# A change to a kernel

A Trainium2 kernel in Tile for eight cores. Each change is traced through the code before it is run; then its result is given, and at the end why.

## The inputs

From the reference program:

~~~python
D_MODEL = 1024
BATCH = 1
SEQ = 256
DEPTH = 1
DN_HEADS = 4
DN_HEAD_DIM = 128
DN_WIDTH = DN_HEADS * DN_HEAD_DIM
DN_CONV = 4
DN_CHUNK = 64
MB_HEADS = 8
MB_HEAD_DIM = 64
MB_WIDTH = MB_HEADS * MB_HEAD_DIM
MB_BLOCK = 256
MB_TOPK = 3
MB_QCHUNK = 32
N_BRANCH = 2
IN_COLS = 4 * DN_WIDTH + 2 * DN_HEADS + 4 * MB_WIDTH + N_BRANCH * D_MODEL
NORM_EPS = 1e-6
kernel_name = 'hybrid_deltanet_moba_gated_block'
_drawn_inputs = setup_float32
def setup_float32(seed: int = 0) -> dict:
    key = jax.random.key(0)
    ks = jax.random.split(key, 16)
    nrm = jax.random.normal
    d = D_MODEL
    dt = jnp.exp(jax.random.uniform(ks[9], (DEPTH, DN_HEADS), minval=np.log(1e-3), maxval=np.log(1e-1)))
    return {
        'x': nrm(ks[0], (BATCH, SEQ, d), jnp.float32),
        'c': nrm(ks[1], (BATCH, d), jnp.float32),
        'w_ada': nrm(ks[2], (DEPTH, d, 3 * d), jnp.float32) * (0.5 * d ** -0.5),
        'b_ada': nrm(ks[3], (DEPTH, 3 * d), jnp.float32) * 0.1,
        'g_pre': 1.0 + 0.02 * nrm(ks[4], (DEPTH, d), jnp.float32),
        'g_post': 1.0 + 0.02 * nrm(ks[5], (DEPTH, d), jnp.float32),
        'w_in': nrm(ks[6], (DEPTH, d, IN_COLS), jnp.float32) * d ** -0.5,
        'conv_w': nrm(ks[7], (DEPTH, DN_CONV, 3 * DN_WIDTH), jnp.float32) * DN_CONV ** -0.5,
        'a_log': jnp.log(jax.random.uniform(ks[8], (DEPTH, DN_HEADS), minval=1.0, maxval=16.0)),
        'dt_bias': dt + jnp.log(-jnp.expm1(-dt)),
        'dn_norm_g': 1.0 + 0.02 * nrm(ks[10], (DEPTH, DN_HEAD_DIM), jnp.float32),
        'w_proj_dn': nrm(ks[11], (DEPTH, DN_WIDTH, d), jnp.float32) * DN_WIDTH ** -0.5,
        'w_proj_mb': nrm(ks[12], (DEPTH, MB_WIDTH, d), jnp.float32) * MB_WIDTH ** -0.5,
        'w_out': nrm(ks[13], (DEPTH, d, d), jnp.float32) * d ** -0.5,
    }
def setup_float32(seed=0):
    import zlib
    import numpy as np
    out = dict(_drawn_inputs(seed))
    spreads = {}
    factors = {'g_pre': 5.577, 'g_post': 60.422, 'dn_norm_g': 27.069}
    for name, (base, spread) in spreads.items():
        noise = np.random.default_rng([zlib.crc32(name.encode()), seed]).standard_normal(out[name].shape)
        drawn = base * np.exp(spread * noise) if base else spread * noise
        out[name] = jnp.asarray(drawn.astype(out[name].dtype))
    for name, factor in factors.items():
        out[name] = (out[name] * factor).astype(out[name].dtype)
    return out
def setup_inputs():
    return {k: jnp.asarray(v).astype(jnp.bfloat16) for k, v in setup_float32(0).items()}
~~~

## The kernel

This version passes the check below.

~~~python
import math
import numpy as np
import ml_dtypes
from concourse import mybir
import concourse.bass as bass
ALL8 = ("core_a", "core_b", "hbm")
AF = mybir.ActivationFunctionType
OP = mybir.AluOpType
AX = mybir.AxisListType
ET = mybir.EngineType
BF = mybir.dt.bfloat16
F16 = mybir.dt.float16
F32 = mybir.dt.float32
EPS = 1e-6
NEG = -1e30
def input_shard_spec():
    return {"w_ada": (None, ALL8, None), "c": (None, ALL8)}
def _const_pack():
    p = np.arange(128)
    P, F = p[:, None], p[None, :]
    ident = np.eye(128)
    mi = np.where(P > F, NEG, 0.0)
    m16s = ((P // 16) == (F // 16)) & (F > P)
    moff = (P // 16) < (F // 16)
    blk = (P % 32) == (F % 32)
    sel = np.zeros((128, 2, 128))
    for b in range(2):
        for j in range(4):
            sel[2 * j + b, b, 32 * j:32 * j + 32] = 1.0
    return np.concatenate([ident, mi, m16s, moff, blk, sel.reshape(128, 256)], axis=1).astype(ml_dtypes.bfloat16)
def _core_pack():
    t = np.zeros((8, 8, 2), np.float32)
    for c in range(8):
        for tap in range(4):
            for b in range(2):
                row = b * 4 + tap
                ident_blk = (c % 2 == 1) and b == 0
                t[c, row, 0] = 0.0 if ident_blk else 1.0
                t[c, row, 1] = (1.0 if tap == 3 else 0.0) if ident_blk else 0.0
    return t
def kernel(tc, ins, outs):
    nc = tc.nc
    cpk = nc.inline_tensor(_const_pack(), name="cpk")
    cpc = nc.inline_tensor(_core_pack(), name="cpc")
    with tc.sbuf_pool(name="sb", bufs=1) as sb, tc.psum_pool(name="ps", bufs=1) as pp, \
            tc.manual_schedule(engines={ET.PE, ET.Activation, ET.DVE, ET.SP}):
        _body(tc, nc, ins, outs, cpk, cpc, sb, pp)
def _body(tc, nc, ins, outs, cpk, cpc, sb, pp):
    G = [list(range(8))]
    out = outs[0]
    V, A, PE, PL, SP = nc.vector, nc.scalar, nc.tensor, nc.gpsimd, nc.sync
    def ps(bank, shape, dt=F32):
        return pp.tile(shape, dt, name=f"ps{bank}", tag=f"ps{bank}")
    def T(shape, dt, name):
        return sb.tile(shape, dt, name=name)
    def mm(o, l, r, start=True, stop=True, **kw):
        PE.matmul(o, lhsT=l, rhs=r, start=start, stop=stop, **kw)
    def ts(o, i, s1, s2=None, op0=OP.mult, op1=None, eng=None):
        kw = {} if op1 is None else {"op1": op1}
        (eng or V).tensor_scalar(out=o, in0=i, scalar1=s1, scalar2=s2, op0=op0, **kw)
    def tt(o, a, b, op, eng=None):
        return (eng or V).tensor_tensor(out=o, in0=a, in1=b, op=op)
    stt = V.scalar_tensor_tensor
    act = A.activation
    def bcast(dst, src, stream, rearrange=None, repeat=None, **kx):
        with tc.collective(replica_groups=G, shared_outs=[dst], sems=1, stream=stream) as cc:
            kw = {"rearrange": rearrange} if rearrange else {"repeat": repeat}
            inc = cc.remote_dma_broadcast_einops(dst, src, remote_sem=cc.sems[0], **kw, **kx)
            cc.wait_inc(cc.sems[0], inc, acquire=[dst])
            return cc
    win = ins["w_in"][0]
    wz = T([128, 512], BF, "wz")
    V.memset(wz[:], 0.0)
    xt = T([128, 2, 1024], BF, "xt")
    A.preload_act_table_set("natural_log_exp_and_others")
    for t in range(2):
        SP.dma_start(out=xt[:, t, :], in_=ins["x"][0, 128 * t:128 * t + 128, :])
    cb = T([128, 7 * 128], BF, "cb")
    A.dma_start(out=cb[:, 0:256], in_=cpk[:, 0:256])
    cc_ = T([128, 1], BF, "cc_")
    A.dma_start(out=cc_[:], in_=ins["c"][0].rearrange("(p o) -> p o", o=1))
    vr = T([128, 128], BF, "vr")
    A.dma_start(out=vr[0:24, :], in_=ins["b_ada"][0].rearrange("(k p) -> k p", p=128))
    wada = T([128, 3072], BF, "wada")
    SP.dma_start(out=wada[:, 0:2048], in_=ins["w_ada"][0, :, 0:2048])
    wabs = T([128, 8], BF, "wabs")
    SP.dma_start(out=vr[24:32, :], in_=ins["g_pre"][0].rearrange("(k p) -> k p", p=128))
    psp = SP.partition_id()
    SP.dma_start(out=wabs[:], in_=win[bass.ds(psp * 128, 128), 2048:2056])
    wdn = T([128, 8, 2, 128], BF, "wdn")
    hsp = (psp // 2) * 128
    off1 = (psp % 2) * 512 + hsp + 512
    off = ((psp % 2) * 1536 + hsp, off1)
    cvr = T([8, 128], BF, "cvr")
    cpt = T([8, 2], F32, "cpt")
    ald = T([128, 2, 4], BF, "ald")
    def ldn(b, lo, hi):
        return SP.dma_start(out=wdn[:, lo:hi, b, :],
                            in_=win[128 * lo:128 * hi, bass.ds(off[b], 128)].rearrange("(k p) c -> p k c", p=128))
    ldn(1, 0, 4)
    ldn(1, 4, 8)
    SP.dma_start(out=cpt[:], in_=cpc[bass.ds(psp, 1), :, :].rearrange("o r c -> (o r) c"))
    SP.dma_start(out=cvr[0:4, :], in_=ins["conv_w"][0][:, bass.ds(hsp, 128)])
    SP.dma_start(out=cvr[4:8, :], in_=ins["conv_w"][0][:, bass.ds(off1, 128)])
    ldn(0, 0, 2)
    SP.dma_start(out=ald[:, 0, :], in_=ins["a_log"][0:1, :].to_broadcast([128, 4]))
    SP.dma_start(out=ald[:, 1, :], in_=ins["dt_bias"][0:1, :].to_broadcast([128, 4]))
    ldn(0, 2, 8)
    wmb = T([128, 8, 256], BF, "wmb")
    wmg = T([128, 8, 2, 128], BF, "wmg")
    wpm = T([64, 8, 128], BF, "wpm")
    wpd = T([128, 4, 128], BF, "wpd")
    xo = T([128, 256], BF, "xo")
    wo = T([128, 8, 1024], BF, "wo")
    def after(ld, cc):
        tc.add_manual_dep(ld.ins, (cc.last_trigger if hasattr(cc, "last_trigger") else cc).ins.name,
                          mybir.DependencyInfo(mybir.DependencyClass.Sync, mybir.DependencyReason.DATA))
    ident, mi, m16s_b, moff_b, blk_b = (cb[:, 128 * i:128 * i + 128] for i in range(5))
    selb = cb[0:8, 640:896]
    onesb = T([128, 128], BF, "onesb")
    V.memset(onesb[:], 1.0)
    meanb = T([128, 128], BF, "meanb")
    V.memset(meanb[:], 1.0 / 128)
    c1 = 128.0 * EPS
    c1h = float(np.float32(np.asarray(c1, ml_dtypes.bfloat16)))
    epsr = T([128, 2, 128], BF, "epsr")
    V.memset(epsr[:, 0, :], c1h)
    V.memset(epsr[:, 1, :], c1 - c1h)
    epst = T([128, 1], F32, "epst")
    V.memset(epst[:], EPS)
    epso = T([128, 1], F32, "epso")
    V.memset(epso[:], EPS + 128.0 * EPS * EPS)
    xp = T([128, 2, 259], BF, "xp")
    V.memset(xp[:, :, 0:3], 0.0)
    pte = PE.partition_id()
    pve = V.partition_id()
    hv = pve // 2
    ppl = PL.partition_id()
    hp = ppl // 2
    pdum = ps(7, [128, 512])
    def dummy(n, w=512):
        for _ in range(n):
            mm(pdum[:, 0:w], wz[:, 0:128], wz[:, 0:w])
    dummy(7)
    xsq = T([128, 2, 1024], BF, "xsq")
    xsa = T([128, 2], F32, "xsa")
    xsd = T([128, 2], F32, "xsd")
    xss = T([128, 2], F32, "xss")
    for t in range(2):
        act(xsq[:, t, 0:512], xt[:, t, 0:512], AF.Square, accum_out=xsa[:, t:t + 1])
        stt(xsq[:, t, 512:1024], xt[:, t, 512:1024], 1.0, xt[:, t, 512:1024], OP.mult, OP.mult,
            accum_out=xsd[:, t:t + 1])
    tt(xss[:], xsa[:], xsd[:], OP.add)
    ec = T([128, 1], F32, "ec")
    lc = T([128, 1], F32, "lc")
    sc_ = T([128, 1], F32, "sc_")
    cs = T([128, 1], BF, "cs")
    xln = T([128, 2], F32, "xln")
    xr_ = T([128, 2], F32, "xr_")
    act(ec[:], cc_[:], AF.Exp, scale=-1.0)
    act(lc[:], ec[:], AF.Ln, bias=1.0)
    act(xln[:], xss[:], AF.Ln, bias=epst[:], scale=1.0 / 1024)
    act(sc_[:], lc[:], AF.Exp, scale=-1.0)
    act(xr_[:], xln[:], AF.Exp, scale=-0.5)
    act(cs[:], cc_[:], AF.Copy, scale=sc_[:, 0:1])
    dgr = T([128, 2, 128], BF, "dgr")
    for t in range(2):
        ts(dgr[:, t, :], ident, xr_[:, t:t + 1])
    ident16 = T([128, 128], F16, "ident16")
    PL.tensor_copy(ident16[:], ident)
    trif = T([128, 128], F32, "trif")
    ts(trif[:], mi, -1.0, op0=OP.is_gt, eng=PL)
    ntri = T([128, 128], F32, "ntri")
    ts(ntri[:], mi, -1.0, -1.0, OP.is_gt, OP.mult, eng=PL)
    suf = T([128, 128], F32, "suf")
    ts(suf[:], mi, -1.0, op0=OP.is_lt, eng=PL)
    wabx = T([128, 8, 8], BF, "wabx")
    bcast(wabx[:], wabs[:], "wab", repeat="R p f -> S p R f")
    pa = ps(6, [128, 16])
    xnT = T([128, 8, 256], BF, "xnT")
    def ada(lo, hi):
        for b in range(lo, hi):
            mm(pa[:, b:b + 1], wada[:, 128 * b:128 * b + 128], cs[:])
    def xtr(k2):
        px = ps(k2, [128, 2, 256])
        for kk in range(2):
            for t in range(2):
                k = 2 * k2 + kk
                mm(px[:, kk, 128 * t:128 * t + 128], xt[:, t, 128 * k:128 * k + 128], dgr[:, t, :])
        if k2 % 2 == 0:
            A.copy(xnT[:, 2 * k2:2 * k2 + 2, :], px[:])
        else:
            V.tensor_copy(xnT[:, 2 * k2:2 * k2 + 2, :], px[:])
    ada(0, 16)
    mine = T([128, 16], F32, "mine")
    V.tensor_copy(mine[:], pa[:])
    every = T([128, 9, 16], F32, "every")
    cce0 = bcast(every[:, 0:8, :], mine[:], "e0", repeat="R p f -> S p R f")
    SP.dma_start(out=cb[:, 256:512], in_=cpk[:, 256:512])
    SP.dma_start(out=wmb[:], in_=win[:, bass.ds(psp * 256 + 2056, 256)].rearrange("(k p) c -> p k c", p=128))
    SP.dma_start(out=cb[:, 512:896], in_=cpk[:, 512:896])
    SP.dma_start(out=wada[:, 2048:3072], in_=ins["w_ada"][0, :, 2048:3072])
    SP.dma_start(out=vr[32:40, :], in_=ins["g_post"][0].rearrange("(k p) -> k p", p=128))
    SP.dma_start(out=vr[40:41, :], in_=ins["dn_norm_g"][0:1, :])
    for b in (1, 0):
        for h in range(2):
            SP.dma_start(out=wmg[:, 4 * h:4 * h + 4, b, :],
                         in_=win[512 * h:512 * h + 512, bass.ds(psp * 128 + 4104 + 1024 * b, 128)].rearrange(
                             "(k p) c -> p k c", p=128))
    pvr = ps(4, [128, 48], BF)
    PE.transpose(pvr[:, 0:32], vr[0:32, :], ident[0:32, 0:32])
    vec = T([128, 40], F32, "vec")
    V.tensor_copy(vec[:, 0:32], pvr[:, 0:32])
    V.tensor_copy(every[:, 8, 0:8], vec[:, 0:8])
    ts(every[:, 8, 8:16], vec[:, 8:16], 1.0, op0=OP.add)
    for k2 in range(3):
        xtr(k2)
    px3 = [ps(3, [128, 256]), ps(5, [128, 256])]
    for kk in range(2):
        for t in range(2):
            mm(px3[kk][:, 128 * t:128 * t + 128], xt[:, t, 128 * (6 + kk):128 * (7 + kk)], dgr[:, t, :])
    for kk in range(2):
        A.copy(xnT[:, 6 + kk, :], px3[kk][:])
    dummy(2)
    cw = T([8, 128], BF, "cw")
    ts(cw[:], cvr[:], cpt[:, 0:1], cpt[:, 1:2], OP.mult, OP.add, eng=PL)
    pcw = ps(4, [128, 8], BF)
    cwc = T([128, 8], F32, "cwc")
    dg = T([128, 8, 128], BF, "dg")
    PE.transpose(pcw[:], cw[:], ident[0:8, 0:8])
    dummy(1)
    A.copy(cwc[:], pcw[:])
    for b in (1, 0):
        tt(dg[:, 4 * b:4 * b + 4, :], ident.unsqueeze(1).to_broadcast([128, 4, 128]),
           cwc[:, 4 * b:4 * b + 4].unsqueeze(2).to_broadcast([128, 4, 128]), OP.mult, eng=PL)
    wown = T([128, 8, 2], BF, "wown")
    ts(wown[:, :, 0:1], wabx[:, :, bass.ds(hv, 1)], -1.0)
    V.tensor_copy(wown[:, :, 1:2], wabx[:, :, bass.ds(hv + 4, 1)])
    mod = T([128, 16], F32, "mod")
    V.tensor_reduce(mod[:], every[:].rearrange("p r f -> p f r"), axis=AX.X, op=OP.add)
    Asc = T([128, 8], F32, "Asc")
    tt(Asc[:], mod[:, 8:16], vec[:, 24:32], OP.mult)
    hT = T([128, 8, 256], BF, "hT")
    for k in (1, 4, 7):
        act(hT[:, k, :], xnT[:, k, :], AF.Identity, scale=Asc[:, k:k + 1], bias=mod[:, k:k + 1])
    al1 = T([128, 4], F32, "al1")
    ea = T([128, 1], F32, "ea")
    nea = T([128, 1], F32, "nea")
    wsc = T([128, 8, 2], BF, "wsc")
    modb = T([128, 8], BF, "modb")
    for k in (0, 2, 3, 5, 6):
        ts(hT[:, k, :], xnT[:, k, :], Asc[:, k:k + 1], mod[:, k:k + 1], OP.mult, OP.add)
        if k == 0:
            tt(wsc[:], wown[:], Asc[:].unsqueeze(2).to_broadcast([128, 8, 2]), OP.mult)
            V.tensor_copy(modb[:], mod[:, 0:8])
    PL.tensor_copy(al1[:, 0:1], ald[:, 0, bass.ds(hp, 1)])
    for t in range(2):
        PL.tensor_copy(al1[:, 2 + t:3 + t], ald[:, 1, bass.ds(hp, 1)])
    pdn = [ps(1, [128, 256]), ps(0, [128, 256])]
    pab = ps(6, [128, 2, 2])
    def proj(b, k):
        mm(pdn[b][:], wdn[:, k, b, :], hT[:, k, :], start=(k == 0), stop=(k == 7))
    for k in (0, 1):
        proj(1, k)
    mm(pab[:].rearrange("p t x -> p (t x)"), wz[:, 0:128], wz[:, 0:4], stop=False)
    for k in range(8):
        for t in range(2):
            mm(pab[:, t, :], xnT[:, k, 128 * t:128 * t + 128], wsc[:, k, :], start=False, stop=False)
    for k in range(8):
        mm(pab[:], modb[:, k:k + 1].to_broadcast([128, 128]), wown[:, k, :].unsqueeze(1).to_broadcast([128, 2, 2]),
           start=False, stop=(k == 7))
    for b, k in ((0, 0), (1, 2), (0, 1), (1, 3), (0, 2), (1, 4), (0, 3), (1, 5), (1, 6), (1, 7), (0, 4), (0, 5)):
        proj(b, k)
    act(ea[:], al1[:, 0:1], AF.Exp)
    xa = T([128, 2], F32, "xa")
    tt(xa[:], pab[:, :, 1], al1[:, 2:4], OP.add)
    bl = T([128, 2], F32, "bl")
    ts(bl[:], pab[:, :, 0], 80.0, op0=OP.min)
    xab = T([128, 2], F32, "xab")
    stt(xab[:], xa[:], -1.0, xa[:], OP.mult, OP.max)
    ts(nea[:], ea[:], -1.0)
    xe = T([128, 2], F32, "xe")
    act(xe[:], xab[:], AF.Exp, scale=-1.0)
    A.copy(xp[:, 1, 3:259], pdn[1][:])
    xl = T([128, 2], F32, "xl")
    act(xl[:], xe[:], AF.Ln, bias=1.0)
    spl = T([128, 2], F32, "spl")
    stt(spl[:], xa[:], 0.0, xl[:], OP.max, OP.add)
    gm = T([128, 2], F32, "gm")
    ts(gm[:], spl[:], nea[:, 0:1])
    eb = T([128, 2], F32, "eb")
    eb1 = T([128, 2], F32, "eb1")
    act(eb[:], bl[:], AF.Exp)
    pmb = [None, None]
    def mbproj(b, lo, hi):
        if lo == 0:
            pmb[b] = ps(2 + b, [128, 256])
        for k in range(lo, hi):
            mm(pmb[b][:], wmb[:, k, 128 * b:128 * b + 128], hT[:, k, :], start=(k == 0), stop=(k == 7))
    pcv = [None, None]
    def conv(b):
        pcv[b] = ps(4 if b else 6, [128, 256])
        for tap in range(4):
            mm(pcv[b][:], dg[:, 4 * b + tap, :], xp[:, b, tap:tap + 256], start=(tap == 0), stop=(tap == 3))
    pC = ps(0, [128, 4])
    pR0 = ps(5, [128, 128])
    pR1 = ps(6, [128, 2, 128])
    conv(1)
    proj(0, 6)
    proj(0, 7)
    mbproj(0, 0, 6)
    mm(pC[:, 0:2], ntri[:], gm[:])
    mm(pC[:, 2:3], suf[:], gm[:, 0:1])
    mm(pR0[:], gm[:, 0:1].to_broadcast([128, 128]), trif[:], stop=False)
    mm(pR0[:], ident, mi, start=False)
    mm(pR1[:, 1, :], gm[:, 1:2].to_broadcast([128, 128]), trif[:], stop=False)
    mm(pR1[:, 1, :], ident, mi, start=False)
    mm(pR1[:, 0, :], gm[:, 1:2].to_broadcast([128, 128]), trif[:])
    y = T([128, 2, 256], BF, "y")
    se = [T([128, 256], F32, f"se{b}") for b in range(2)]
    sl = [T([128, 256], F32, f"sl{b}") for b in range(2)]
    sg = [T([128, 256], F32, f"sg{b}") for b in range(2)]
    E0 = T([128, 256], F16, "E0")
    E1 = T([128, 128], F16, "E1")
    bcol = T([128, 3], F32, "bcol")
    mbs = T([64, 8, 256], BF, "mbs")
    EY = T([128, 2, 128], F16, "EY")
    EN = T([128, 2, 128], F16, "EN")
    ts(eb1[:], eb[:], 1.0, op0=OP.add)
    V.tensor_copy(xp[:, 0, 3:259], pdn[0][:])
    V.tensor_copy(bcol[:], pC[:, 0:3])
    act(se[1][:], pcv[1][:], AF.Exp, scale=-1.0)
    act(sl[1][:], se[1][:], AF.Ln, bias=1.0)
    act(sg[1][:], sl[1][:], AF.Exp, scale=-1.0)
    act(E0[:, 0:128], pR0[:], AF.Exp, bias=bcol[:, 0:1])
    act(E1[:], pR1[:, 1, :], AF.Exp, bias=bcol[:, 1:2])
    act(E0[:, 128:256], pR1[:, 0, :], AF.Exp, bias=bcol[:, 2:3])
    sqk = T([128, 256], BF, "sqk")
    y1i = tt(y[:, 1, :], pcv[1][:], sg[1][:], OP.mult)
    vx = T([128, 8 * 256], BF, "vx")
    ccvx = bcast(vx[:].rearrange("p (r f) -> p r f", r=8), y[:, 1, :], "vx", repeat="R p f -> S p R f")
    ld = SP.dma_start(out=wpm[:], in_=ins["w_proj_mb"][0][:, bass.ds(psp * 128, 128)].rearrange("(k p) c -> p k c", p=64))
    after(ld, y1i)
    SP.dma_start(out=wpd[:], in_=ins["w_proj_dn"][0][:, bass.ds(psp * 128, 128)].rearrange("(k p) c -> p k c", p=128))
    for j in range(4):
        SP.dma_start(out=xo[32 * j:32 * j + 32, :], in_=ins["x"][0, bass.ds(psp * 32, 32), 256 * j:256 * j + 256])
    tt(sqk[:], y[:, 1, :], y[:, 1, :], OP.mult)
    tt(EN[:, 0, :], E0[:, 0:128], moff_b, OP.mult, eng=PL)
    tt(EN[:, 1, :], E1[:], moff_b, OP.mult, eng=PL)
    pss = ps(0, [128, 2])
    pKk = ps(7, [128, 384])
    mm(pKk[:, 0:256], y[:, 1, 0:128], y[:, 1, :])
    mm(pKk[:, 256:384], y[:, 1, 128:256], y[:, 1, 128:256])
    for t in range(2):
        mm(pss[:, t:t + 1], sqk[:, 128 * t:128 * t + 128], onesb[:, 0:1])
    mbproj(0, 6, 8)
    mbproj(1, 0, 8)
    den = T([128, 2], F32, "den")
    stt(den[:], pss[:], EPS, eb1[:], OP.add, OP.mult)
    sj = T([128, 2], F32, "sj")
    V.reciprocal(sj[:], den[:])
    Y = T([128, 2, 128], F16, "Y")
    NT = T([128, 2, 128], F16, "NT")
    dblk = (pKk[:, 0:128], pKk[:, 256:384])
    for t in range(2):
        tt(EY[:, t, :], (E0[:, 0:128], E1[:])[t], m16s_b, OP.mult)
        stt(Y[:, t, :], dblk[t], sj[:, t:t + 1], EY[:, t, :], OP.mult, OP.mult)
    A.copy(mbs[:, 0, :], pmb[0][0:64, :])
    A.copy(mbs[:, 1, :], pmb[0][64:128, :])
    PL.tensor_copy(mbs[:, 4:6, :], mbs[:, 0:2, :])
    A.copy(mbs[:, 2, :], pmb[1][0:64, :])
    mb3 = A.copy(mbs[:, 3, :], pmb[1][64:128, :])
    PL.tensor_copy(mbs[:, 6:8, :], mbs[:, 2:4, :])
    mbx = T([64, 8 * 256], BF, "mbx")
    zx = T([128, 8 * 256], BF, "zx")
    ccmb = bcast(mbx[:].rearrange("p (r f) -> p r f", r=8), mbs[:], "mb", rearrange="R p S f -> S p R f")
    pfil = [None]
    def fil(n):
        for _ in range(n):
            mm(pfil[0][:], wz[:, 0:128], wz[:, 0:256])
    def pair(name):
        return T([128, 2, 128], F16, name)
    def pp2(bank, dt=F32):
        return ps(bank, [128, 2, 128], dt)
    def mm2(p, l, r, start=True, stop=True):
        for t in range(2):
            mm(p[:, t, :], l[:, t, :], r[:, t, :], start=start, stop=stop)
    pmg = {}
    gtl = {}
    def merge(b, lo, hi):
        if lo == 0:
            pmg[b] = ps(mgbank[b], [128, 256])
        for k in range(lo, hi):
            mm(pmg[b][:], wmg[:, k, b, :], hT[:, k, :], start=(k == 0), stop=(k == 7))
    mgbank = {1: 3, 0: 1}
    mgbank[0] = 6
    N = pair("N")
    A21 = T([128, 128], F16, "A21")
    Q0 = T([128, 256], F16, "Q0")
    Q1 = T([128, 128], F16, "Q1")
    pX = pp2(4, F16)
    for t in range(2):
        PE.transpose(pX[:, t, :], Y[:, t, :], ident16[:])
    pag = ps(6, [128, 8])
    for b in range(8):
        mm(pag[:, b:b + 1], wada[:, 2048 + 128 * b:2048 + 128 * b + 128], cs[:])
    mine2 = T([128, 8], F32, "mine2")
    every2 = T([128, 8, 8], F32, "every2")
    X = pair("X")
    A.copy(X[:], pX[:])
    Gt = pair("Gt0")
    tt(Gt[:], ident16[:].unsqueeze(1).to_broadcast([128, 2, 128]), Y[:], OP.subtract)
    A.copy(mine2[:], pag[:])
    bcast(every2[:], mine2[:], "e1", repeat="R p f -> S p R f")
    pa1, pa2 = pp2(5), pp2(1)
    mm2(pa1, Y, X)
    mm2(pa2, X, Y)
    X2, Y2 = pair("X2"), pair("Y2")
    A.copy(X2[:], pa1[:])
    V.tensor_copy(Y2[:], pa2[:])
    conv(0)
    stt(NT[:, 0, :], dblk[0], sj[:, 0:1], EN[:, 0, :], OP.mult, OP.mult)
    lnk = T([128, 2], F32, "lnk")
    act(lnk[:], pss[:], AF.Ln, bias=epst[:])
    pG = pp2(5)
    mm2(pG, X2, Gt)
    pa1, pa2 = pp2(4), pp2(1)
    mm2(pa1, Y2, X2)
    mm2(pa2, X2, Y2)
    X4, Y4, Gt1 = pair("X4"), pair("Y4"), pair("Gt1")
    tt(Gt1[:], pG[:], Gt[:], OP.add)
    A.copy(X4[:], pa1[:])
    V.tensor_copy(Y4[:], pa2[:])
    act(se[0][:], pcv[0][:], AF.Exp, scale=-1.0)
    stt(NT[:, 1, :], dblk[1], sj[:, 1:2], EN[:, 1, :], OP.mult, OP.mult)
    vsc = T([128, 2], F32, "vsc")
    act(vsc[:], lnk[:], AF.Exp, scale=0.5)
    merge(1, 0, 2)
    pG = pp2(5)
    mm2(pG, X4, Gt1)
    pa1 = pp2(4)
    mm2(pa1, Y4, X4)
    pN = pp2(2, F16)
    for t in range(2):
        PE.transpose(pN[:, t, :], NT[:, t, :], ident16[:])
    X8, Gt2 = pair("X8"), pair("Gt2")
    tt(Gt2[:], pG[:], Gt1[:], OP.add)
    A.copy(X8[:], pa1[:])
    A.copy(N[:], pN[:])
    act(sl[0][:], se[0][:], AF.Ln, bias=1.0)
    stt(A21[:], pKk[:, 128:256], sj[:, 0:1], E0[:, 128:256], OP.mult, OP.mult)
    act(sg[0][:], sl[0][:], AF.Exp, scale=-1.0)
    merge(1, 2, 4)
    pG = pp2(5)
    mm2(pG, X8, Gt2)
    Gt3 = pair("Gt3")
    tt(Gt3[:], pG[:], Gt2[:], OP.add)
    ot = ((pte // 2) * 2 + 1) * 256
    otv = ((ppl // 2) * 2 + 1) * 256
    pV = pp2(2)
    for t in range(2):
        mm(pV[:, t, :], vx[:, bass.ds(ot + 128 * t, 128)], ident)
    Vb = T([128, 2, 128], BF, "Vb")
    for t in range(2):
        act(Vb[:, t, :], pV[:, t, :], AF.Copy, scale=vsc[:, t:t + 1])
    mo = (pte // 4) * 256
    pS = ps(0, [128, 384])
    mm(pS[:, 0:128], mbx[:, bass.ds(mo, 128)], mbx[:, bass.ds(mo + 512, 128)], stop=False)
    mm(pS[:, 0:128], mi, ident, start=False)
    mm(pS[:, 128:384], mbx[:, bass.ds(mo + 128, 128)], mbx[:, bass.ds(mo + 512, 256)], stop=False)
    mm(pS[:, 256:384], mi, ident, start=False)
    mx = T([128, 2], F32, "mx")
    nmx = T([128, 2], F32, "nmx")
    tt(y[:, 0, :], pcv[0][:], sg[0][:], OP.mult)
    cczx = bcast(zx[:].rearrange("p (r f) -> p r f", r=8), y[:, 0, :], "zx", repeat="R p f -> S p R f")
    for h in range(8):
        ld = SP.dma_start(out=wo[:, h, :], in_=ins["w_out"][0, 128 * h:128 * h + 128, :])
        if h == 0:
            after(ld, mb3)
    mzs = T([64, 256], BF, "mzs")
    PL.tensor_copy(mzs[:], mbx[:, bass.ds((ppl // 4) * 256 + 6 * 256, 256)])
    me, ml, ms2 = T([64, 256], F32, "me"), T([64, 256], F32, "ml"), T([64, 256], F32, "ms2")
    pF, pFt, pZ = pp2(4), pp2(1), pp2(5)
    mm2(pFt, N, Gt3)
    mm2(pF, Gt3, N)
    mm(pZ[:, 1, :], Gt3[:, 1, :], ident16[:])
    mm(pZ[:, 0, :], Gt3[:, 0, :], Vb[:, 0, :])
    pvn = ps(2, [128, 2, 64])
    for t in range(2):
        mm(pvn[:, t, :], mbx[:, bass.ds(mo + 4 * 256 + 128 * t, 128)], ident[0:64, 0:64])
    merge(1, 4, 7)
    F1, Ft1 = pair("F1"), pair("Ft1")
    ZK = T([128, 2, 128], BF, "ZK0")
    V.tensor_copy(Ft1[:], pFt[:])
    A.copy(F1[:], pF[:])
    V.tensor_copy(ZK[:], pZ[:])
    V.tensor_reduce(mx[:, 0:1], pS[:, 0:128], axis=AX.X, op=OP.max)
    vn = T([128, 2, 64], BF, "vn")
    A.copy(vn[:], pvn[:])
    act(me[:], mzs[:], AF.Exp, scale=-1.0)
    pZ, pF, pFt = pp2(5), pp2(4), pp2(1)
    mm2(pFt, F1, Ft1)
    mm2(pF, Ft1, F1)
    mm2(pZ, Ft1, ZK)
    pKq = ps(7, [128, 384])
    mm(pKq[:, 0:256], y[:, 1, 0:128], y[:, 0, :])
    mm(pKq[:, 256:384], y[:, 1, 128:256], y[:, 0, 128:256])
    merge(1, 7, 8)
    pgv = ps(2, [128, 16], BF)
    PE.transpose(pgv[:, 0:9], vr[32:41, :], ident[32:41, 32:41])
    merge(0, 0, 1)
    F2, Ft2 = pair("F2"), pair("Ft2")
    ZK1 = T([128, 2, 128], BF, "ZK1")
    V.tensor_copy(Ft2[:], pFt[:])
    A.copy(F2[:], pF[:])
    V.tensor_reduce(mx[:, 1:2], pS[:, 128:384], axis=AX.X, op=OP.max)
    ts(nmx[:], mx[:], -0.125)
    tt(ZK1[:], ZK[:], pZ[:], OP.subtract)
    P = T([128, 3, 128], BF, "P")
    sm = T([128, 2], F32, "sm")
    rs = T([128, 2], F32, "rs")
    gv = T([128, 16], F32, "gv")
    A.copy(gv[:, 0:9], pgv[:, 0:9])
    act(P[:, 0, :], pS[:, 0:128], AF.Exp, bias=nmx[:, 0:1], scale=0.125, accum_out=sm[:, 0:1])
    pZ, pFt = pp2(5), pp2(1)
    mm2(pFt, F2, Ft2)
    mm2(pZ, Ft2, ZK1)
    merge(0, 1, 4)
    Ft4 = pair("Ft4")
    ZK2 = T([128, 2, 128], BF, "ZK2")
    A.copy(Ft4[:], pFt[:])
    stt(Q1[:], pKq[:, 256:384], sj[:, 1:2], E1[:], OP.mult, OP.mult)
    tt(ZK2[:], ZK1[:], pZ[:], OP.add)
    act(P[:, 1:3, :].rearrange("p a f -> p (a f)"), pS[:, 128:384], AF.Exp, bias=nmx[:, 1:2], scale=0.125,
        accum_out=sm[:, 1:2])
    stt(Q0[:], pKq[:, 0:256], sj[:, 0:1], E0[:], OP.mult, OP.mult)
    act(ml[:], me[:], AF.Ln, bias=1.0)
    zz = T([128, 256], F32, "zz")
    ts(zz[:], zx[:, bass.ds(otv, 256)], gv[:, 8:9], eng=PL)
    sqq = T([128, 256], BF, "sqq")
    act(sqq[:], y[:, 0, :], AF.Square)
    pZ = pp2(5)
    mm2(pZ, Ft4, ZK2)
    ZK3 = T([128, 2, 128], BF, "ZK3")
    tt(ZK3[:], ZK2[:], pZ[:], OP.add)
    act(ms2[:], ml[:], AF.Exp, scale=-1.0)
    msz = T([64, 256], F32, "msz")
    tt(msz[:], ms2[:], mzs[:], OP.mult, eng=PL)
    V.reciprocal(rs[:], sm[:])
    ts(P[:, 0, :], P[:, 0, :], rs[:, 0:1])
    ts(P[:, 1:3, :], P[:, 1:3, :], rs[:, 1:2])
    merge(0, 4, 7)
    pM = [ps(0, [128, 128]), ps(5, [128, 128])]
    for i in range(2):
        mm(pM[0][:], epsr[:, i, :], sqq[:, 0:128], start=(i == 0), stop=False)
    identf = T([128, 128], F32, "identf")
    PL.tensor_copy(identf[:], ident)
    selff = T([8, 256], F32, "selff")
    PL.tensor_copy(selff[:], selb)
    blkf = T([128, 128], F32, "blkf")
    PL.tensor_copy(blkf[:], blk_b)
    pR2, pP = ps(4, [128, 128]), ps(7, [128, 128])
    mm(pR2[:], A21[:], ZK3[:, 0, :])
    mm(pP[:], ZK3[:, 1, :], Q1[:])
    pO = [ps(1, [128, 128]), ps(3, [128, 128])]
    mm(pO[0][:], ZK3[:, 0, :], Q0[:, 0:128])
    pPT = ps(2, [128, 3, 128], BF)
    for i in range(3):
        PE.transpose(pPT[:, i, :], P[:, i, :], ident)
    R2 = T([128, 128], BF, "R2")
    P22 = T([128, 128], BF, "P22")
    osq, poz, oln, orr, od, odx = [], [], [], [], [], []
    for t in range(2):
        osq.append(T([128, 128], BF, f"osq{t}"))
        poz.append(T([128, 128], F32, f"poz{t}"))
        oln.append(T([128, 128], F32, f"oln{t}"))
        orr.append(T([128, 128], F32, f"orr{t}"))
        od.append(T([128, 128], BF, f"od{t}"))
        odx.append(T([128, 8, 128], BF, f"odx{t}"))
    ge = {b: T([128, 256], F32, f"ge{b}") for b in range(2)}
    gl = {b: T([128, 256], F32, f"gl{b}") for b in range(2)}
    gates = {b: T([128, 256], F32, f"gg{b}") for b in range(2)}
    act(ge[1][:], pmg[1][:], AF.Exp, scale=-1.0)
    A.copy(P22[:], pP[:])
    tt(R2[:], Vb[:, 1, :], pR2[:], OP.subtract)
    act(osq[0][:], pO[0][:], AF.Square)
    PT = T([128, 384], BF, "PT")
    V.tensor_copy(PT[:], pPT[:].rearrange("p a b -> p (a b)"))
    mm(pO[1][:], ZK3[:, 0, :], Q0[:, 128:256], stop=False)
    mm(pO[1][:], R2[:], P22[:], start=False)
    mm(pM[0][:], meanb[:], osq[0][:], start=False)
    for i in range(2):
        mm(pM[1][:], epsr[:, i, :], sqq[:, 128:256], start=(i == 0), stop=False)
    tt(poz[0][:], pO[0][:], zz[:, 0:128], OP.mult)
    act(osq[1][:], pO[1][:], AF.Square)
    pOm = ps(4, [64, 256])
    mm(pOm[:], vn[:, 0, :], PT[:, 0:256], stop=False)
    mm(pOm[:, 128:256], vn[:, 1, :], PT[:, 256:384], start=False)
    mm(pM[1][:], meanb[:], osq[1][:], start=False)
    merge(0, 7, 8)
    om = T([64, 256], BF, "om")
    omx = T([64, 8, 256], BF, "omx")
    tt(om[:], pOm[:], msz[:], OP.mult)
    bcast(omx[:], om[:], "om", repeat="R p f -> S p R f")
    for t in range(2):
        act(oln[t][:], pM[t][:], AF.Ln, bias=epso[:])
        act(orr[t][:], oln[t][:], AF.Exp, scale=-0.5)
        if t == 1:
            tt(poz[1][:], pO[1][:], zz[:, 128:256], OP.mult)
        tt(od[t][:], poz[t][:], orr[t][:], OP.mult)
        bcast(odx[t][:], od[t][:], f"od{t}", repeat="R p f -> S p R f")
    red2 = T([128, 8], F32, "red2")
    gtf = T([128, 8], F32, "gtf")
    gpc = T([128, 8], F32, "gpc")
    gpT = T([8, 128], F32, "gpT")
    GP = T([128, 256], F32, "GP")
    V.tensor_reduce(red2[:], every2[:].rearrange("p r f -> p f r"), axis=AX.X, op=OP.add)
    tt(gtf[:], red2[:], vec[:, 16:24], OP.add)
    tt(gpc[:], gv[:, 0:8], gtf[:], OP.mult)
    pgt = ps(2, [8, 128])
    pd0 = ps(0, [128, 512])
    def tdum(n):
        for _ in range(n):
            mm(pd0[:], wz[:, 0:128], wz[:])
    tdum(1)
    PE.transpose(pgt[:], gpc[:], identf[:])
    V.tensor_copy(gpT[:], pgt[:])
    pGP = ps(2, [128, 2, 128])
    for b in range(2):
        mm(pGP[:, b, :], selff[:, 128 * b:128 * b + 128], gpT[:])
    tdum(2)
    act(gl[1][:], ge[1][:], AF.Ln, bias=1.0)
    act(ge[0][:], pmg[0][:], AF.Exp, scale=-1.0)
    act(gates[1][:], gl[1][:], AF.Exp, scale=-1.0)
    act(gl[0][:], ge[0][:], AF.Ln, bias=1.0)
    act(gates[0][:], gl[0][:], AF.Exp, scale=-1.0)
    A.copy(GP[:], pGP[:].rearrange("p b f -> p (b f)"))
    gdn, gmb = gates[0], gates[1]
    sl_ = (slice(0, 128), slice(128, 256))
    t1 = T([128, 256], BF, "t1")
    t2 = T([128, 256], BF, "t2")
    mmx = T([128, 8, 32], BF, "mmx")
    pYm = ps(4, [128, 256])
    for k in range(8):
        mm(pYm[:], wpm[:, k, :], omx[:, k, :], start=(k == 0), stop=(k == 7))
    tt(t1[:], pYm[:], gmb[:], OP.mult)
    pYd = [ps(1, [128, 128]), ps(7, [128, 128])]
    for t in range(2):
        for h in range(4):
            mm(pYd[t][:], wpd[:, h, :], odx[t][:, 2 * h, :], start=(h == 0), stop=(h == 3))
        tt(t2[:, sl_[t]], pYd[t][:], gdn[:, sl_[t]], OP.mult)
        tt(mmx[:].rearrange("p s r -> p (s r)")[:, sl_[t]], t1[:, sl_[t]], t2[:, sl_[t]], OP.add)
    tdum(3)
    mxr = T([128, 8, 32], BF, "mxr")
    bcast(mxr[:], mmx[:], "mx", rearrange="R p S r -> S p R r")
    pWo = ps(3, [128, 256])
    for k in range(8):
        for j2 in range(4):
            mm(pWo[32 * j2:32 * j2 + 32, :], mxr[:, k, :], wo[:, k, 256 * j2:256 * j2 + 256],
               start=(k == 0), stop=(k == 7), tile_position=(0, 32 * j2))
    fsq = T([128, 256], BF, "fsq")
    fss = T([128, 1], F32, "fss")
    act(fsq[:], pWo[:], AF.Square, accum_out=fss[:])
    pfs = ps(5, [128, 1])
    mm(pfs[:], blkf[:], fss[:])
    fln = T([128, 1], F32, "fln")
    act(fln[:], pfs[:], AF.Ln, bias=epst[:], scale=1.0 / 1024)
    fr = T([128, 1], F32, "fr")
    act(fr[:], fln[:], AF.Exp, scale=-0.5)
    gf = T([128, 256], F32, "gf")
    tt(gf[:], pWo[:], GP[:], OP.mult)
    fo = T([128, 256], BF, "fo")
    stt(fo[:], gf[:], fr[:], xo[:], OP.mult, OP.add)
    fin = T([32, 8, 4, 256], BF, "fin")
    bcast(fin[:], fo[:], "fo", repeat="R (j r) f -> S r R j f", sizes={"j": 4})
    SP.dma_start(out=out[0].rearrange("(s r) f -> r s f", s=8), in_=fin[:].rearrange("r s j f -> r s (j f)"))
~~~

## The check

Each version is built for the chip and then run in the instruction-level simulator with its race detector on. The run must end, and the outputs must be finite and agree with the reference within bounds. A version can fail by a data race, a semaphore race, a deadlock, NaN or inf, wrong values, a read of memory that it has not written, or a refusal by the build. The simulator fills memory that was never written with NaN and refuses most reads of bytes that still belong to an earlier tile. Tile gives a tile its slot at its first write; tiles of one tag take their slots in the order in which the code first writes them, while other ready work may be reordered; a deadlock over slots is found when the kernel is built.

## Change 1, to the kernel above

~~~diff
--- before.py
+++ after.py
@@ -102,10 +102,7 @@
     SP.dma_start(out=cpt[:], in_=cpc[bass.ds(psp, 1), :, :].rearrange("o r c -> (o r) c"))
     SP.dma_start(out=cvr[0:4, :], in_=ins["conv_w"][0][:, bass.ds(hsp, 128)])
     SP.dma_start(out=cvr[4:8, :], in_=ins["conv_w"][0][:, bass.ds(off1, 128)])
-    ldn(0, 0, 2)
-    SP.dma_start(out=ald[:, 0, :], in_=ins["a_log"][0:1, :].to_broadcast([128, 4]))
-    SP.dma_start(out=ald[:, 1, :], in_=ins["dt_bias"][0:1, :].to_broadcast([128, 4]))
-    ldn(0, 2, 8)
+    ldn(0, 0, 8)
     wmb = T([128, 8, 256], BF, "wmb")
     wmg = T([128, 8, 2, 128], BF, "wmg")
     wpm = T([64, 8, 128], BF, "wpm")
@@ -163,6 +160,9 @@
     act(sc_[:], lc[:], AF.Exp, scale=-1.0)
     act(xr_[:], xln[:], AF.Exp, scale=-0.5)
     act(cs[:], cc_[:], AF.Copy, scale=sc_[:, 0:1])
+    A.dma_start(out=ald[:, 0, :], in_=ins["a_log"][0:1, :].to_broadcast([128, 4]))
+    A.dma_start(out=ald[:, 1, :], in_=ins["dt_bias"][0:1, :].to_broadcast([128, 4]))
+    A.dma_start(out=cb[:, 256:512], in_=cpk[:, 256:512])
     dgr = T([128, 2, 128], BF, "dgr")
     for t in range(2):
         ts(dgr[:, t, :], ident, xr_[:, t:t + 1])
@@ -196,7 +196,6 @@
     V.tensor_copy(mine[:], pa[:])
     every = T([128, 9, 16], F32, "every")
     cce0 = bcast(every[:, 0:8, :], mine[:], "e0", repeat="R p f -> S p R f")
-    SP.dma_start(out=cb[:, 256:512], in_=cpk[:, 256:512])
     SP.dma_start(out=wmb[:], in_=win[:, bass.ds(psp * 256 + 2056, 256)].rearrange("(k p) c -> p k c", p=128))
     SP.dma_start(out=cb[:, 512:896], in_=cpk[:, 512:896])
     SP.dma_start(out=wada[:, 2048:3072], in_=ins["w_ada"][0, :, 2048:3072])
@@ -229,10 +228,10 @@
     dg = T([128, 8, 128], BF, "dg")
     PE.transpose(pcw[:], cw[:], ident[0:8, 0:8])
     dummy(1)
-    A.copy(cwc[:], pcw[:])
-    for b in (1, 0):
-        tt(dg[:, 4 * b:4 * b + 4, :], ident.unsqueeze(1).to_broadcast([128, 4, 128]),
-           cwc[:, 4 * b:4 * b + 4].unsqueeze(2).to_broadcast([128, 4, 128]), OP.mult, eng=PL)
+    al1 = T([128, 4], F32, "al1")
+    PL.tensor_copy(al1[:, 0:1], ald[:, 0, bass.ds(hp, 1)])
+    for t in range(2):
+        PL.tensor_copy(al1[:, 2 + t:3 + t], ald[:, 1, bass.ds(hp, 1)])
     wown = T([128, 8, 2], BF, "wown")
     ts(wown[:, :, 0:1], wabx[:, :, bass.ds(hv, 1)], -1.0)
     V.tensor_copy(wown[:, :, 1:2], wabx[:, :, bass.ds(hv + 4, 1)])
@@ -242,8 +241,9 @@
     tt(Asc[:], mod[:, 8:16], vec[:, 24:32], OP.mult)
     hT = T([128, 8, 256], BF, "hT")
     for k in (1, 4, 7):
+        if k == 4:
+            A.copy(cwc[:], pcw[:])
         act(hT[:, k, :], xnT[:, k, :], AF.Identity, scale=Asc[:, k:k + 1], bias=mod[:, k:k + 1])
-    al1 = T([128, 4], F32, "al1")
     ea = T([128, 1], F32, "ea")
     nea = T([128, 1], F32, "nea")
     wsc = T([128, 8, 2], BF, "wsc")
@@ -253,24 +253,30 @@
         if k == 0:
             tt(wsc[:], wown[:], Asc[:].unsqueeze(2).to_broadcast([128, 8, 2]), OP.mult)
             V.tensor_copy(modb[:], mod[:, 0:8])
-    PL.tensor_copy(al1[:, 0:1], ald[:, 0, bass.ds(hp, 1)])
-    for t in range(2):
-        PL.tensor_copy(al1[:, 2 + t:3 + t], ald[:, 1, bass.ds(hp, 1)])
+    for b in (1, 0):
+        tt(dg[:, 4 * b:4 * b + 4, :], ident.unsqueeze(1).to_broadcast([128, 4, 128]),
+           cwc[:, 4 * b:4 * b + 4].unsqueeze(2).to_broadcast([128, 4, 128]), OP.mult, eng=PL)
     pdn = [ps(1, [128, 256]), ps(0, [128, 256])]
     pab = ps(6, [128, 2, 2])
+    ordk = (0, 2, 3, 1, 5, 4, 6, 7)
     def proj(b, k):
-        mm(pdn[b][:], wdn[:, k, b, :], hT[:, k, :], start=(k == 0), stop=(k == 7))
-    for k in (0, 1):
-        proj(1, k)
+        mm(pdn[b][:], wdn[:, k, b, :], hT[:, k, :], start=(k == ordk[0]), stop=(k == ordk[-1]))
+    proj(1, 0)
     mm(pab[:].rearrange("p t x -> p (t x)"), wz[:, 0:128], wz[:, 0:4], stop=False)
     for k in range(8):
         for t in range(2):
             mm(pab[:, t, :], xnT[:, k, 128 * t:128 * t + 128], wsc[:, k, :], start=False, stop=False)
+    for k in (2, 3):
+        proj(1, k)
     for k in range(8):
         mm(pab[:], modb[:, k:k + 1].to_broadcast([128, 128]), wown[:, k, :].unsqueeze(1).to_broadcast([128, 2, 2]),
            start=False, stop=(k == 7))
-    for b, k in ((0, 0), (1, 2), (0, 1), (1, 3), (0, 2), (1, 4), (0, 3), (1, 5), (1, 6), (1, 7), (0, 4), (0, 5)):
-        proj(b, k)
+    for k in (1, 5, 4, 6):
+        proj(1, k)
+    proj(0, 0)
+    proj(1, 7)
+    for k in (2, 3, 1):
+        proj(0, k)
     act(ea[:], al1[:, 0:1], AF.Exp)
     xa = T([128, 2], F32, "xa")
     tt(xa[:], pab[:, :, 1], al1[:, 2:4], OP.add)
@@ -280,8 +286,8 @@
     stt(xab[:], xa[:], -1.0, xa[:], OP.mult, OP.max)
     ts(nea[:], ea[:], -1.0)
     xe = T([128, 2], F32, "xe")
+    A.copy(xp[:, 1, 3:259], pdn[1][:])
     act(xe[:], xab[:], AF.Exp, scale=-1.0)
-    A.copy(xp[:, 1, 3:259], pdn[1][:])
     xl = T([128, 2], F32, "xl")
     act(xl[:], xe[:], AF.Ln, bias=1.0)
     spl = T([128, 2], F32, "spl")
@@ -306,9 +312,8 @@
     pR0 = ps(5, [128, 128])
     pR1 = ps(6, [128, 2, 128])
     conv(1)
-    proj(0, 6)
-    proj(0, 7)
-    mbproj(0, 0, 6)
+    for k in (5, 4, 6, 7):
+        proj(0, k)
     mm(pC[:, 0:2], ntri[:], gm[:])
     mm(pC[:, 2:3], suf[:], gm[:, 0:1])
     mm(pR0[:], gm[:, 0:1].to_broadcast([128, 128]), trif[:], stop=False)
@@ -316,6 +321,7 @@
     mm(pR1[:, 1, :], gm[:, 1:2].to_broadcast([128, 128]), trif[:], stop=False)
     mm(pR1[:, 1, :], ident, mi, start=False)
     mm(pR1[:, 0, :], gm[:, 1:2].to_broadcast([128, 128]), trif[:])
+    mbproj(0, 0, 5)
     y = T([128, 2, 256], BF, "y")
     se = [T([128, 256], F32, f"se{b}") for b in range(2)]
     sl = [T([128, 256], F32, f"sl{b}") for b in range(2)]
@@ -353,7 +359,7 @@
     mm(pKk[:, 256:384], y[:, 1, 128:256], y[:, 1, 128:256])
     for t in range(2):
         mm(pss[:, t:t + 1], sqk[:, 128 * t:128 * t + 128], onesb[:, 0:1])
-    mbproj(0, 6, 8)
+    mbproj(0, 5, 8)
     mbproj(1, 0, 8)
     den = T([128, 2], F32, "den")
     stt(den[:], pss[:], EPS, eb1[:], OP.add, OP.mult)
@@ -464,19 +470,19 @@
     for t in range(2):
         act(Vb[:, t, :], pV[:, t, :], AF.Copy, scale=vsc[:, t:t + 1])
     mo = (pte // 4) * 256
-    pS = ps(0, [128, 384])
-    mm(pS[:, 0:128], mbx[:, bass.ds(mo, 128)], mbx[:, bass.ds(mo + 512, 128)], stop=False)
-    mm(pS[:, 0:128], mi, ident, start=False)
-    mm(pS[:, 128:384], mbx[:, bass.ds(mo + 128, 128)], mbx[:, bass.ds(mo + 512, 256)], stop=False)
-    mm(pS[:, 256:384], mi, ident, start=False)
     mx = T([128, 2], F32, "mx")
     nmx = T([128, 2], F32, "nmx")
-    tt(y[:, 0, :], pcv[0][:], sg[0][:], OP.mult)
+    y0i = tt(y[:, 0, :], pcv[0][:], sg[0][:], OP.mult)
     cczx = bcast(zx[:].rearrange("p (r f) -> p r f", r=8), y[:, 0, :], "zx", repeat="R p f -> S p R f")
-    for h in range(8):
+    def ldo(h, dep=None):
         ld = SP.dma_start(out=wo[:, h, :], in_=ins["w_out"][0, 128 * h:128 * h + 128, :])
-        if h == 0:
-            after(ld, mb3)
+        if dep is not None:
+            after(ld, dep)
+    ldo(0, mb3)
+    ldo(1)
+    ldo(2, y0i)
+    ldo(3)
+    ldo(4)
     mzs = T([64, 256], BF, "mzs")
     PL.tensor_copy(mzs[:], mbx[:, bass.ds((ppl // 4) * 256 + 6 * 256, 256)])
     me, ml, ms2 = T([64, 256], F32, "me"), T([64, 256], F32, "ml"), T([64, 256], F32, "ms2")
@@ -485,10 +491,15 @@
     mm2(pF, Gt3, N)
     mm(pZ[:, 1, :], Gt3[:, 1, :], ident16[:])
     mm(pZ[:, 0, :], Gt3[:, 0, :], Vb[:, 0, :])
+    pS = ps(0, [128, 384])
+    mm(pS[:, 0:128], mbx[:, bass.ds(mo, 128)], mbx[:, bass.ds(mo + 512, 128)], stop=False)
+    mm(pS[:, 0:128], mi, ident, start=False)
+    mm(pS[:, 128:384], mbx[:, bass.ds(mo + 128, 128)], mbx[:, bass.ds(mo + 512, 256)], stop=False)
+    mm(pS[:, 256:384], mi, ident, start=False)
     pvn = ps(2, [128, 2, 64])
     for t in range(2):
         mm(pvn[:, t, :], mbx[:, bass.ds(mo + 4 * 256 + 128 * t, 128)], ident[0:64, 0:64])
-    merge(1, 4, 7)
+    merge(1, 4, 5)
     F1, Ft1 = pair("F1"), pair("Ft1")
     ZK = T([128, 2, 128], BF, "ZK0")
     V.tensor_copy(Ft1[:], pFt[:])
@@ -505,35 +516,35 @@
     pKq = ps(7, [128, 384])
     mm(pKq[:, 0:256], y[:, 1, 0:128], y[:, 0, :])
     mm(pKq[:, 256:384], y[:, 1, 128:256], y[:, 0, 128:256])
-    merge(1, 7, 8)
     pgv = ps(2, [128, 16], BF)
     PE.transpose(pgv[:, 0:9], vr[32:41, :], ident[32:41, 32:41])
-    merge(0, 0, 1)
+    merge(1, 5, 6)
     F2, Ft2 = pair("F2"), pair("Ft2")
     ZK1 = T([128, 2, 128], BF, "ZK1")
     V.tensor_copy(Ft2[:], pFt[:])
     A.copy(F2[:], pF[:])
+    tt(ZK1[:], ZK[:], pZ[:], OP.subtract)
     V.tensor_reduce(mx[:, 1:2], pS[:, 128:384], axis=AX.X, op=OP.max)
     ts(nmx[:], mx[:], -0.125)
-    tt(ZK1[:], ZK[:], pZ[:], OP.subtract)
     P = T([128, 3, 128], BF, "P")
     sm = T([128, 2], F32, "sm")
     rs = T([128, 2], F32, "rs")
     gv = T([128, 16], F32, "gv")
     A.copy(gv[:, 0:9], pgv[:, 0:9])
-    act(P[:, 0, :], pS[:, 0:128], AF.Exp, bias=nmx[:, 0:1], scale=0.125, accum_out=sm[:, 0:1])
     pZ, pFt = pp2(5), pp2(1)
     mm2(pFt, F2, Ft2)
     mm2(pZ, Ft2, ZK1)
-    merge(0, 1, 4)
+    merge(1, 6, 8)
+    merge(0, 0, 2)
     Ft4 = pair("Ft4")
     ZK2 = T([128, 2, 128], BF, "ZK2")
     A.copy(Ft4[:], pFt[:])
-    stt(Q1[:], pKq[:, 256:384], sj[:, 1:2], E1[:], OP.mult, OP.mult)
+    act(P[:, 0, :], pS[:, 0:128], AF.Exp, bias=nmx[:, 0:1], scale=0.125, accum_out=sm[:, 0:1])
     tt(ZK2[:], ZK1[:], pZ[:], OP.add)
     act(P[:, 1:3, :].rearrange("p a f -> p (a f)"), pS[:, 128:384], AF.Exp, bias=nmx[:, 1:2], scale=0.125,
         accum_out=sm[:, 1:2])
     stt(Q0[:], pKq[:, 0:256], sj[:, 0:1], E0[:], OP.mult, OP.mult)
+    V.reciprocal(rs[:], sm[:])
     act(ml[:], me[:], AF.Ln, bias=1.0)
     zz = T([128, 256], F32, "zz")
     ts(zz[:], zx[:, bass.ds(otv, 256)], gv[:, 8:9], eng=PL)
@@ -546,10 +557,9 @@
     act(ms2[:], ml[:], AF.Exp, scale=-1.0)
     msz = T([64, 256], F32, "msz")
     tt(msz[:], ms2[:], mzs[:], OP.mult, eng=PL)
-    V.reciprocal(rs[:], sm[:])
+    stt(Q1[:], pKq[:, 256:384], sj[:, 1:2], E1[:], OP.mult, OP.mult)
     ts(P[:, 0, :], P[:, 0, :], rs[:, 0:1])
-    ts(P[:, 1:3, :], P[:, 1:3, :], rs[:, 1:2])
-    merge(0, 4, 7)
+    merge(0, 2, 5)
     pM = [ps(0, [128, 128]), ps(5, [128, 128])]
     for i in range(2):
         mm(pM[0][:], epsr[:, i, :], sqq[:, 0:128], start=(i == 0), stop=False)
@@ -580,9 +590,9 @@
     ge = {b: T([128, 256], F32, f"ge{b}") for b in range(2)}
     gl = {b: T([128, 256], F32, f"gl{b}") for b in range(2)}
     gates = {b: T([128, 256], F32, f"gg{b}") for b in range(2)}
-    act(ge[1][:], pmg[1][:], AF.Exp, scale=-1.0)
     A.copy(P22[:], pP[:])
     tt(R2[:], Vb[:, 1, :], pR2[:], OP.subtract)
+    ts(P[:, 1:3, :], P[:, 1:3, :], rs[:, 1:2])
     act(osq[0][:], pO[0][:], AF.Square)
     PT = T([128, 384], BF, "PT")
     V.tensor_copy(PT[:], pPT[:].rearrange("p a b -> p (a b)"))
@@ -597,7 +607,7 @@
     mm(pOm[:], vn[:, 0, :], PT[:, 0:256], stop=False)
     mm(pOm[:, 128:256], vn[:, 1, :], PT[:, 256:384], start=False)
     mm(pM[1][:], meanb[:], osq[1][:], start=False)
-    merge(0, 7, 8)
+    merge(0, 5, 8)
     om = T([64, 256], BF, "om")
     omx = T([64, 8, 256], BF, "omx")
     tt(om[:], pOm[:], msz[:], OP.mult)
@@ -607,8 +617,11 @@
         act(orr[t][:], oln[t][:], AF.Exp, scale=-0.5)
         if t == 1:
             tt(poz[1][:], pO[1][:], zz[:, 128:256], OP.mult)
-        tt(od[t][:], poz[t][:], orr[t][:], OP.mult)
+        odi = tt(od[t][:], poz[t][:], orr[t][:], OP.mult)
         bcast(odx[t][:], od[t][:], f"od{t}", repeat="R p f -> S p R f")
+    ldo(5, odi)
+    ldo(6)
+    ldo(7)
     red2 = T([128, 8], F32, "red2")
     gtf = T([128, 8], F32, "gtf")
     gpc = T([128, 8], F32, "gpc")
@@ -622,19 +635,13 @@
     def tdum(n):
         for _ in range(n):
             mm(pd0[:], wz[:, 0:128], wz[:])
-    tdum(1)
-    PE.transpose(pgt[:], gpc[:], identf[:])
-    V.tensor_copy(gpT[:], pgt[:])
-    pGP = ps(2, [128, 2, 128])
-    for b in range(2):
-        mm(pGP[:, b, :], selff[:, 128 * b:128 * b + 128], gpT[:])
-    tdum(2)
+    tdum(4)
+    act(ge[1][:], pmg[1][:], AF.Exp, scale=-1.0)
     act(gl[1][:], ge[1][:], AF.Ln, bias=1.0)
     act(ge[0][:], pmg[0][:], AF.Exp, scale=-1.0)
     act(gates[1][:], gl[1][:], AF.Exp, scale=-1.0)
     act(gl[0][:], ge[0][:], AF.Ln, bias=1.0)
     act(gates[0][:], gl[0][:], AF.Exp, scale=-1.0)
-    A.copy(GP[:], pGP[:].rearrange("p b f -> p (b f)"))
     gdn, gmb = gates[0], gates[1]
     sl_ = (slice(0, 128), slice(128, 256))
     t1 = T([128, 256], BF, "t1")
@@ -650,9 +657,15 @@
             mm(pYd[t][:], wpd[:, h, :], odx[t][:, 2 * h, :], start=(h == 0), stop=(h == 3))
         tt(t2[:, sl_[t]], pYd[t][:], gdn[:, sl_[t]], OP.mult)
         tt(mmx[:].rearrange("p s r -> p (s r)")[:, sl_[t]], t1[:, sl_[t]], t2[:, sl_[t]], OP.add)
-    tdum(3)
     mxr = T([128, 8, 32], BF, "mxr")
     bcast(mxr[:], mmx[:], "mx", rearrange="R p S r -> S p R r")
+    PE.transpose(pgt[:], gpc[:], identf[:])
+    V.tensor_copy(gpT[:], pgt[:])
+    pGP = ps(2, [128, 2, 128])
+    for b in range(2):
+        mm(pGP[:, b, :], selff[:, 128 * b:128 * b + 128], gpT[:])
+    A.copy(GP[:], pGP[:].rearrange("p b f -> p (b f)"))
+    tdum(2)
     pWo = ps(3, [128, 256])
     for k in range(8):
         for j2 in range(4):
~~~

### Trace

1. The diff, hunk by hunk.
 - The ald loads leave SP and go to the Activation queue with cb[:, 256:512]; ldn(0, 0, 8) becomes one load.
 - The al1 copies go ahead of the dg products on Pool, and the cwc copy sits between the hT writes for k=1 and k=4.
 - proj order becomes ordk = (0,2,3,1,5,4,6,7), on banks 1 and 0; pab stays on bank 6.
 - The xp copy and xe swap places; mbproj(0) splits at 5 (bank 2).
 - pS (bank 0) moves behind pF/pFt/pZ; the wo loads become ldo with new dependencies.
 - merge(1) splits into 0-2, 2-4, 4-5, 5-6, 6-8 (bank 3); merge(0) into 0-2, 2-5, 5-8 (bank 6).
 - ZK1, the exp of P[:, 0, :], rs and Q1 change places on DVE and Activation.
 - `ts(P[:, 1:3, :] ...)` moves behind the R2 line.
 - `act(ge[1][:], pmg[1][:] ...)` moves from before P22 to after tdum(4).
 - The pgt/pGP block (bank 2) moves behind the mx broadcast; the tdum counts change.

2. Early loads. Is ald written before al1 reads it? Both A.dma_start lines precede the al1 copies in the code, and `al1[:, 0:1], ald[:, 0, ...]` is a tracked read. `ald` and `cb` are allocated earlier. cb[:, 256:512] holds m16s_b and moff_b, whose first readers are EN and EY, far later. The DMA operands are plain, same-dtype copies, which the Trainium skill's DMA page allows from the Activation queue. Closed.

3. cwc and dg. pcw is written by the transpose on bank 4; its copy now comes after hT[:,1]. The next bank 4 tile is pcv[1] in conv(1), which reads dg, which reads cwc, so the copy precedes it on every path. On Activation the copy waits for the transpose, whose input cw comes from Pool ahead of the al1 copies in the code, and stands behind hT[:,1], which waits for Asc and mod; neither needs cwc or dg. No loop.

4. proj flags. Taking b=1: k=0 with start, then 2,3, then 1,5,4,6, then 7 with stop. That is eight, each once. For b=0: 0, then 2,3,1, then 5,4,6,7 behind conv(1); again eight, start at k=0, stop at k=7. The group on pdn[0] stays alone on bank 0, and pab alone on bank 6. pC (bank 0) is first written after proj(0,7), and its slot waits for the xp[:,0] copy of pdn[0] on DVE. Does that copy come after something that needs pC? On DVE, `V.tensor_copy(xp[:, 0, 3:259], pdn[0][:])` precedes the bcol copy of pC, and before it stand eb1 and the gm chain. No loop. mbproj(0) runs 0-5 and then 5-8; that is whole.

5. pS on bank 0. The previous bank 0 tile is pss, last read by lnk, well before. pS is now written after pZ; its first reader mx[:, 0:1] follows in code. The PE order pFt, pF, pZ, pS asks nothing of DVE beyond Gt3 and Vb. The next bank 0 tile, pM[0], needs the two P exps, which need nmx, which needs both reduces; all stand before pM[0]. Closed. ZK1 is now written ahead of the second reduce, with pZ already issued; ZK2 reads it afterwards.

6. ldo. `after(ld, dep)` gets mb3, y0i and odi, each a compute result created before its load, so `cc.ins` is the same form as with y1i. SP issues in order: ldo(5..7) wait for od[1], and the next SP consumers are the fin store only. wo is read at pWo, past the mx broadcast. No loop is seen.

7. P normalization. Who reads P[:, 1:3]? The lines `PE.transpose(pPT[:, i, :], P[:, i, :], ident)` for i = 0,1,2 stand above `R2 = T(...)`. The scaling `ts(P[:, 1:3, :], P[:, 1:3, :], rs[:, 1:2])` now stands below. By code order the transposes for i=1 and 2 take the unnormalized exponentials, and the scaling becomes a write after that read whose result nothing uses. pOm columns 128:256 are then too large by sm[:, 1]. That would give finite wrong values, if the run gets so far.

8. The moved ge[1]. Which bank holds its operand? `mgbank = {1: 3, 0: 1}` and then `mgbank[0] = 6`, so pmg[1] is tag ps3 with one buffer. Which tile follows it in ps3? `pO = [ps(1, [128, 128]), ps(3, [128, 128])]`: pO[1], first written by `mm(pO[1][:], ZK3[:, 0, :], Q0[:, 128:256], stop=False)`. In the earlier code ge[1] stood above this matmul. Now it stands after tdum(4), below it.

9. Following the waits. pO[1] takes its slot at that first write, so the matmul waits for the release of pmg[1], and the release depends on every accessor of pmg[1], ge[1] included. ge[1] is on Activation. Before it on the same engine, in code order, stands `act(osq[1][:], pO[1][:], AF.Square)`, then oln[0], orr[0], oln[1], orr[1]. osq[1] needs pO[1], complete after the second matmul. So pO[1] waits for ge[1], ge[1] is behind osq[1] on Activation, and osq[1] waits for pO[1].

10. Can Activation run ge[1] ahead of osq[1]? The kernel opens `tc.manual_schedule(engines={ET.PE, ET.Activation, ET.DVE, ET.SP})`, which names Activation and PE, so the written order is kept on both; the Trainium skill's ScalarE queue is strict FIFO as well. PE offers a second cycle: tdum(4) and oln[1] sit behind pM[1], which needs osq[1]. Nothing opens the loop.

11. Remaining places. pmg[0] on bank 6: ge[0] was already late, and no later ps6 tile exists after it; harmless. pgt and pGP on bank 2 follow pPT, which DVE reads into PT; GP is copied before gf reads it. On Activation the GP copy follows all gates. tdum writes pd0 on bank 0 after oln[0] has read pM[0]. These close.

12. Weighing. The cycle over the ps3 slot is certain under the fixed order and is met when the kernel is built. The unnormalized P of step 7 is a value fault that only a finished run would show, so it comes second. The forecast is a deadlock over tag ps3 between pmg[1] and pO[1].

Verdict before the run: it deadlocks (chance of passing: 2 in 100).

### Result

The version deadlocked.

~~~text
concourse.bass_interp.DeadlockException: Deadlock detected!
Tile ps3_699 (needed by I-731, InstMatmult from kernel.py::57) is waiting for a slot of tag 'ps3' (without tag= or offset=, a tile's tag is its name) of pool 'ps' (bufs=1); all of that tag's slots are held by ps3_540.
If the tiles on a line above must be live at the same time, raise bufs= for their tag or give some of them another tag.
Core 0, ins I-732, InstMatmult from kernel.py::57 deadlocked waiting for instruction I-731, InstMatmult from kernel.py::57 to start in instruction I-732
Core 0, ins I-733, InstMatmult from kernel.py::57 deadlocked waiting for instruction I-732, InstMatmult from kernel.py::57 to start in instruction I-733
Core 0, ins I-737, InstActivation from kernel.py::605 deadlocked waiting for instruction I-732, InstMatmult from kernel.py::57 to complete in instruction I-737
Core 0, ins I-741, InstMatmult from kernel.py::57 deadlocked waiting for instruction I-737, InstActivation from kernel.py::605 to complete in instruction I-741
Core 0, ins I-741, InstMatmult from kernel.py::57 deadlocked waiting for instruction I-740, InstMatmult from kernels/tile_own_00f23d
~~~

## Trying a fix

Step 9 found this: I-731 is the first write of `pO[1]` (ps3_699), I-737 is `osq[1]`, and ps3_540 is `pmg[1]`, held until the late `ge[1]`. All eight banks are occupied, so `ge[1]` must come earlier. Step 7's late scaling of `P[:, 1:3, :]` needs mending too.

~~~diff
--- before.py
+++ after.py
@@ -575,4 +575,5 @@
     pO = [ps(1, [128, 128]), ps(3, [128, 128])]
     mm(pO[0][:], ZK3[:, 0, :], Q0[:, 0:128])
+    ts(P[:, 1:3, :], P[:, 1:3, :], rs[:, 1:2])
     pPT = ps(2, [128, 3, 128], BF)
     for i in range(3):
@@ -591,7 +592,7 @@
     gl = {b: T([128, 256], F32, f"gl{b}") for b in range(2)}
     gates = {b: T([128, 256], F32, f"gg{b}") for b in range(2)}
+    act(ge[1][:], pmg[1][:], AF.Exp, scale=-1.0)
     A.copy(P22[:], pP[:])
     tt(R2[:], Vb[:, 1, :], pR2[:], OP.subtract)
-    ts(P[:, 1:3, :], P[:, 1:3, :], rs[:, 1:2])
     act(osq[0][:], pO[0][:], AF.Square)
     PT = T([128, 384], BF, "PT")
@@ -637,5 +638,4 @@
             mm(pd0[:], wz[:, 0:128], wz[:])
     tdum(4)
-    act(ge[1][:], pmg[1][:], AF.Exp, scale=-1.0)
     act(gl[1][:], ge[1][:], AF.Ln, bias=1.0)
     act(ge[0][:], pmg[0][:], AF.Exp, scale=-1.0)
~~~

`ge[1]` now needs only the finished merge(1) and stands ahead of `osq[1]`, so `pmg[1]` is released before `pO[1]` needs the slot. The scaling precedes the transposes and needs only `rs` and `P`, both earlier on DVE. No tile is added. The remaining risk is a second fault that the deadlock hid, such as in the moved loads or the late `pgt` block; their recounted waits close, so a pass is likely. Chance of passing: 88 in 100.

The patched version passed the check.

The run confirms the two moves together; neither was run alone, nor was the patched version run on a chip. Restoring `ge[1]` cures the deadlock for the check and gives up its late place. "All eight banks are occupied, so `ge[1]` must come earlier" is false: `pPT` is copied to `PT` above the first write of `pO[1]`, so by the code `pO[1]` could take tag `ps2`, an untested repair. "Both earlier on DVE" is false for `P`: `P[:, 1:3, :]` is written by an `act(...)` on Activation. That line stands earlier, and `rs` already waits for it through `sm`, so the moved scaling makes no loop.

## Why change 1 failed

A one-slot tag passes to its next tile only after every reader of the earlier one has run; the message's `bufs=1` and the code's order give this. Before the change `ge[1]` stood ahead of `osq[1]` on Activation and needed nothing from `pO[1]`. For the scaling, Tile orders accesses as written: a transpose written above an in-place update reads the old values.

On a chip. The build stops while the instructions are being ordered, so no program exists and nothing reaches a chip.

The trace in hindsight. The forecast was right. Steps 8 and 9 decided it.

Step 5 is false where it says the order "asks nothing of DVE beyond Gt3 and Vb": `Vb` is written by `act(Vb[:, t, :], ...)` on Activation, as is `N`, by `A.copy(N[:], pN[:])`. Its conclusion stands.

Step 4 is false where it puts `pdn[0]` on bank 0: `pdn = [ps(1, [128, 256]), ps(0, [128, 256])]` puts `pdn[0]` on bank 1 and `pdn[1]` on bank 0. So the slot of `pC` waits for `A.copy(xp[:, 1, 3:259], pdn[1][:])` on Activation, not for the `xp[:, 0]` copy on DVE. There is still no loop, because `conv(1)`, which stands before `pC` on PE, already needs that copy.

Step 10's "so the written order is kept on both" rested on a guess at `manual_schedule`, whose rule is not printed; the result agrees with it. Its "second cycle" is none of its own: `ge[1]` reads nothing that `tdum(4)` writes, and `oln[1]` waiting for `osq[1]` by way of `pM[1]` only closes over the same slot.

Step 7's second fault, transposing `P[:, 1:3, :]` before its scaling, was never run by itself, since the deadlock came first. The patched version scales before the transposes.

To carry over. When an access to a tile is moved later, find the tile that takes its slot next and check that nothing the moved access waits for, ahead of it on its engine or through other engines, needs that next tile.
